# A change to a kernel

A Trainium2 kernel in raw Bass. Each change is traced through the code before it is run; then its result is given, and at the end why.

## The inputs

From the reference program:

~~~python
D_MODEL = 1024
BATCH = 1
SEQ = 256
DEPTH = 2
N_A_LAYERS = DEPTH // 2
N_B_LAYERS = DEPTH - N_A_LAYERS
RMS_EPS = 1e-6
RET_HEADS = D_MODEL // 256
RET_QK_DIM = D_MODEL // RET_HEADS
RET_V_DIM = 2 * D_MODEL // RET_HEADS
RET_IN_WIDTH = 6 * D_MODEL
RET_CHUNK = 128
RET_ROT_BASE = 10000.0
GN_EPS = 1e-6
ATT_HEADS = 16
ATT_HEAD_DIM = D_MODEL // ATT_HEADS
DIL_GROUPS = ((128, 1), (512, 4), (2048, 16))
N_GROUPS = 3
ATT_BLOCK = 128
ROPE_THETA = 500000.0
ROPE_DIMS = ATT_HEAD_DIM // 4
Q_WIDTH = N_GROUPS * ATT_HEADS * ATT_HEAD_DIM
D_FF = 2816
CONV_WIDTH = 3
MEM_LEN = 256
EPS = 1e-6
GLA_HEADS = 4
GLA_DV = 96
GLA_DK = 48
GLA_QK = GLA_HEADS * GLA_DK
GLA_WIDTH = GLA_HEADS * GLA_DV
GLA_GATE_RANK = 16
GLA_TAU = 16.0
GLA_CHUNK = 64
CONV_WIDTH_2 = 256
CONV_K = 3
MLA_HEADS = 6
MLA_NOPE = 64
MLA_ROPE = 32
MLA_V = 64
MLA_Q_RANK = 256
MLA_KV_RANK = 256
MLA_WIDTH = MLA_HEADS * MLA_V
ROPE_BASE = 10000.0
Q_BLOCK = 128
D_MIX = GLA_WIDTH + CONV_WIDTH_2 + MLA_WIDTH
def setup_inputs(seed=0):
    out = dict(first_inputs(seed))
    for name, value in second_inputs(seed + 1).items():
        if name != "x":
            out[name + "_2"] = value
    return out
def setup_inputs(seed=0):
    import zlib
    import numpy as np
    out = dict(_drawn_inputs(seed))
    spreads = {}
    factors = {'kv_norm': 3.264,
     'norm_ffn_post': 2.89,
     'ffn_conv_b': 2.833,
     'norm_mix_2': 4.492,
     'gla_b_gate_2': 44.078,
     'gla_norm_2': 64.0,
     'mla_q_norm_2': 8.0,
     'mla_kv_norm_2': 8.0,
     'norm_xattn_2': 29.041,
     'norm_mem_2': 27.652,
     'norm_final_2': 7.945}
    for name, (base, spread) in spreads.items():
        noise = np.random.default_rng([zlib.crc32(name.encode()), seed]).standard_normal(out[name].shape)
        drawn = base * np.exp(spread * noise) if base else spread * noise
        out[name] = __import__('jax').numpy.asarray(drawn.astype(out[name].dtype))
    for name, factor in factors.items():
        out[name] = (out[name] * factor).astype(out[name].dtype)
    return out
~~~

## The kernel

This version passes the check below. Parts that the changes do not touch are left out, as marked.

~~~python
from contextlib import ExitStack
import numpy as np
import concourse.bass as bass
from concourse import mybir
ALU = mybir.AluOpType
ACT = mybir.ActivationFunctionType
F32 = mybir.dt.float32
F32R = mybir.dt.float32r
I32 = mybir.dt.int32
AX_X = mybir.AxisListType.X
P = 128
SEQ = 256
NT = SEQ // P
D = 1024
KD = D // P
DEPTH = 2
RET_HEADS, RET_QK, RET_V = 4, 256, 512
RET_KT = RET_HEADS * RET_V // P
ATT_HEADS, ATT_HD, GROUPS = 16, 64, ((128, 1), (512, 4), (2048, 16))
NG = len(GROUPS)
# ... lines 21 to 28 left out
D_FF = 2816
# ... lines 30 to 33 left out
GLA_H, GLA_DK, GLA_DV, GLA_C, GLA_RANK, GLA_TAU = 4, 48, 96, 64, 16, 16.0
GQK, GV = GLA_H * GLA_DK, GLA_H * GLA_DV
NCHUNK = SEQ // GLA_C
CONV = 256
MLA_H, NOPE, MROPE, MV = 6, 64, 32, 64
MQK = NOPE + MROPE
MLA_W = MLA_H * MV
# ... lines 41 to 44 left out
MIX_TILES = (0, 1, 2, 5, 6, 7, 3, 4)
NEG = -1.0e30
SPLITS = (GQK, GQK, GV, GLA_RANK, GV, CONV, CONV, CONV, CONV, RANK, RANK, MROPE, MLA_W)
CUT = np.cumsum((0,) + SPLITS)
# ... lines 49 to 54 stand in the diff
    for h in range(RET_HEADS):
        blocks.append(("block", "ret_w_in", 0, np.concatenate([r(RET_QK) + h * RET_QK, r(RET_QK) + D + h * RET_QK]), r(KD)))
        blocks.append(("block", "ret_w_in", 0, r(RET_V) + 2 * D + h * RET_V, r(KD)))
        blocks.append(("block", "ret_w_in", 0, r(RET_V) + 4 * D + h * RET_V, r(KD)))
    blocks.append(("out", "ret_w_out", 0, r(D), r(RET_KT)))
    def ffn(layer):
        for i in range(FF_TILES):
            cols = np.concatenate([r(P) + i * P + half * D_FF for half in range(2)])
            blocks.append(("block", "ffn_w_up", layer, cols, r(KD)))
# ... lines 64 to 68 left out
    for b in range(PAIRS):
        cols = np.concatenate([r(ATT_HD) + g * gw + (2 * b + h) * ATT_HD for h in range(2) for g in range(NG)])
        blocks.append(("block", "att_w_kv", None, cols, r(KD)))
        blocks.append(("block", "att_w_kv", None, cols + NG * gw, r(KD)))
        blocks.append(("block", "att_w_q", 0, cols, r(KD)))
# ... lines 74 to 78 left out
    for l in range(DEPTH):
        blocks.append(("block", "mem_wk_2", l, mem, r(KD)))
        for cols in (part(9, 10), part(0, 1, 3), part(2)):
# ... lines 82 to 86 left out
        for cols in (part(11, 12), part(4), pairs(5, 7), pairs(6, 8)):
            blocks.append(("block", "w_in_2", l, cols, r(KD)))
# ... lines 89 to 93 left out
def chunk_plan():
    chunks, starts, at = [], [], 0
    for kind, name, layer, cols, ks in weight_blocks():
        step = 2 if kind == "out" else KD if len(cols) * KD == CW else 4
        for k in range(0, len(ks), step):
            chunks.append((name, layer, cols, ks[k:k + step]))
            starts.append(at)
            at += P * len(ks[k:k + step]) * len(cols)
# ... lines 102 to 108 stand in the diff
    COLS[_name] = _at
    _at += _n
NCOLS = _at
def shape_tables():
# ... lines 113 to 115 left out
    ident = np.eye(P, dtype=f)
# ... lines 117 to 122 left out
    ret = np.concatenate(decay + [cos, cos, sin, sin], axis=1)
    place = np.concatenate([n[t::NT] for t in range(NT)])
# ... lines 125 to 133 left out
    def by_token(t):
        t = np.concatenate([t, t], axis=1).astype(f)[place].reshape(NT, P, 1, ROPE_DIMS)
        return np.broadcast_to(t, (NT, P, ITEMS, ROPE_DIMS)).transpose(1, 0, 2, 3).reshape(P, -1)
    dil = np.concatenate(masks + [by_token(np.cos(ang)), by_token(np.sin(ang))], axis=1)
    causal = [np.where((tok[:, None] + qt * P) >= np.arange((qt + 1) * P)[None, :], f(0), f(NEG)).astype(f) for qt in range(NT)]
    same = (tok[:, None] // GLA_C) == (tok[None, :] // GLA_C)
    upto = (same & (tok[:, None] <= tok[None, :])).astype(f)
    after = (same & (tok[:, None] > tok[None, :])).astype(f)
# ... lines 142 to 148 stand in the diff
    ctx = ExitStack()
    with ctx:
        def sb(name, shape, dt=F32):
            return ctx.enter_context(nc.sbuf_tensor(name, shape, dt))
        def sem(name):
            return ctx.enter_context(nc.semaphore(name))
        raw = sb("raw", [P, RAW, CW])
        whi = sb("whi", [P, RING, CW], F32R)
        wlo = sb("wlo", [P, RING, CW], F32R)
        x = sb("x", [P, NT, D])
        xn = sb("xn", [P, NT, D])
        ahl = sb("ahl", [P, KD, 2, SEQ], F32R)
        ahi, alo = ahl[:, :, 0, :], ahl[:, :, 1, :]
        bhi = sb("bhi", [P, 2 * KD, SEQ], F32R)
        blo = sb("blo", [P, 2 * KD, SEQ], F32R)
        ident = sb("ident", [P, P])
        cols = sb("cols", [P, NCOLS])
        gain_row = sb("gain_row", [P, D])
        tables = sb("tables", [P, 2048])
        wgate = sb("wgate", [GLA_RANK + 1, DEPTH * GQK])
        rope_c = sb("rope_c", [P, NT, MLA_H, MROPE])
        rope_s = sb("rope_s", [P, NT, MLA_H, MROPE])
        stat = sb("stat", [P, 96])
# ... lines 172 to 174 left out
        sq_sum, rstd, var_eps, half = stat[:, 0:8], stat[:, 8:16], stat[:, 16:24], stat[:, 24:32]
        mx, nmx, den, rden = stat[:, 32:34], stat[:, 34:36], stat[:, 36:38], stat[:, 38:40]
        bn6 = stat[:, 40:52].rearrange("p (t c) -> p t c", t=NT)
        mv = stat[:, 52:56].rearrange("p (t c) -> p t c", t=NT)
        posf = stat[:, 56:58]
        dec = stat[0:GLA_DK, 60:68]
        ones = stat[:, 70:71]
# ... lines 182 to 188 stand in the diff
        acc = bank[:, :, :].rearrange("p (t n) c -> p t (n c)", t=NT)
        def cut(at, *shape):
            n = int(np.prod(shape))
# ... lines 192 to 243 left out
        ocat = xn[:, :, 0:768]
        causal = tables[:, 0:384]
        upto, after = tables[:, 384:512], tables[:, 512:640]
# ... lines 247 to 250 left out
        e_kT = tables[:, 1024:2048].rearrange("p (h m) -> p h m", h=MEM_H)
        e_v = gain_row[:, :].rearrange("p (t c) -> p t c", t=NT)
        e_qT = cut(4096, MEM_H, SEQ)
# ... lines 254 to 260 stand in the diff
        tables_in = sem("tables_in")
        small_in = sem("small_in")
        gain_in = sem("gain_in")
        mem_in_sem = sem("mem_in")
        w_landed = [sem(f"w_landed{i}") for i in range(RAW)]
        hi_ready, lo_ready, chunk_used = sem("hi_ready"), sem("lo_ready"), sem("chunk_used")
# ... lines 267 to 297 left out
        class Walk:
# ... lines 299 to 307 left out
            def next_block(self, reader):
                p = self.block % 2
                before = dict(self.by[p])
# ... lines 311 to 316 stand in the diff
            return ATT_HEADS + (l + 1) * MLA_H + l * MEM_H
        post_scratch = cut(10000, NT, D)
        def mix_base(l):
            return RET_HEADS + ATT_HEADS + (l + 1) * MLA_H + l * MEM_H
# ... lines 321 to 334 stand in the diff
                if rounds >= 2:
                    with sp.Fori(0, rounds) as i:
                        for m in range(RAW):
                            load(c + m, i * RAW, i * (RAW * P * width[c]))
# ... lines 339 to 342 left out
            for t in range(NT):
                sp.wait_ge(x_ready, NT * 4 + t + 1)
                sp.dma_start(out[t * P:(t + 1) * P, :], xn[:, t, :]).then_inc(stored, 16)
            sp.wait_ge(stored, 16 * NT)
        @block.gpsimd
# ... lines 348 to 353 stand in the diff
            pool.wait_ge(pool_init, 3)
            def inverse_root(out, n, signal, key):
                pool.wait_ge(rstd_step, w.up("step"))
                pool.tensor_tensor(out, var_eps[:, 0:n], half[:, 0:n], ALU.pow).then_inc(signal, 1)
# ... lines 358 to 366 left out
            def ffn_rsqrt():
                for t in range(NT):
# ... lines 369 to 371 left out
                    pool.tensor_tensor(x_rstd[:, t:t + 1], x_var[:, t:t + 1], half[:, 0:1], ALU.pow).then_inc(x_rstd_ready, 1)
# ... lines 373 to 386 left out
            def load_gain(row):
                pool.dma_start(gain_row[:, :], rows_in[row].partition_broadcast(P)).then_inc(gain_in, 16)
# ... lines 389 to 397 left out
            pool.dma_start(tables[:, 0:NT * DIL_W + 2 * DIL_ROPE], dil_in).then_inc(tables_in, 16)
# ... lines 399 to 408 left out
            pool.dma_start(tables[:, 0:656], sec_in).then_inc(tables_in, 16)
# ... lines 410 to 421 left out
            for l in range(DEPTH):
# ... lines 423 to 429 left out
                for f in range(2):
                    pool.tensor_scalar(c_o[:, f, :], c_u[:, f, :], cols[:, cw + f * 3 + 2:cw + f * 3 + 3], None, ALU.mult).then_inc(conv_pool, 1)
# ... lines 432 to 448 left out
            pool.wait_ge(mixed, mix_base(DEPTH - 1) + MEM_H)
# ... lines 450 to 452 left out
        def _(pe):
# ... lines 454 to 458 left out
            def begin_block(reader):
                p, _, before = w.next_block(reader)
# ... lines 461 to 469 left out
            def tokens(reader, hi, lo, k0=0, lhs_ready=None, between=(), tile=in_order):
# ... lines 471 to 475 left out
                between = list(between)
                while k < left:
                    c = w.chunk
                    pe.wait_ge(lo_ready, c + 1)
                    slot = c % RING
                    for s in range(len(ks)):
                        if lhs_ready is not None and s % 2 == 0:
                            lhs_ready(k, k + 2)
                        sl = slice(s * wd, (s + 1) * wd)
                        for t in range(NT):
                            mm = product(pair[:, p, t, 0:wd], tile(hi[:, k0 + k, :], t), tile(lo[:, k0 + k, :], t),
                                         whi[:, slot, sl], wlo[:, slot, sl], k == 0, k == left - 1)
# ... lines 488 to 490 left out
                        if s % 2 and between:
                            between.pop(0)()
                    w.chunk += 1
            def features(reader, hi, lo, k0=0, lhs_ready=None, between=()):
                p = begin_block(reader)
# ... lines 496 to 504 stand in the diff
                            sl = slice(s * 512 + f * P, s * 512 + (f + 1) * P)
                            kk = k0 + k + s
                            mm = product(pair[:, p, f // 2, (f % 2) * SEQ:(f % 2 + 1) * SEQ],
                                         whi[:, slot, sl], wlo[:, slot, sl], hi[:, kk, :], lo[:, kk, :],
                                         k + s == 0 and f % 2 == 0, k + s == KD - 1)
                        if s == 3:
                            mm.then_inc(chunk_used, 1)
                        if s % 2 and between:
                            between.pop(0)()
                    w.chunk += 1
            def up_tile(lhs_ready=None, between=(), merged=True):
                p = begin_block("v")
                between = list(between)
                c = w.chunk
                pe.wait_ge(lo_ready, c + 1)
                slot = c % RING
                for k in range(KD):
                    if lhs_ready is not None and k % 2 == 0:
# ... lines 523 to 536 left out
            def to_model(hi, lo, tiles, first, last, into=None, between=(), tile_ready=None):
                between = list(between)
                c = w.chunk
                pe.wait_ge(lo_ready, c + 1)
# ... lines 541 to 569 left out
            def nothing():
# ... lines 571 to 577 left out
            def loaded(t, k):
                if k == 0:
                    pe.wait_ge(x_in_sem[t], 16)
# ... lines 581 to 601 left out
            def mem_turn(l, half):
# ... lines 603 to 605 left out
                for g in range(2):
                    for i in range(2):
                        k = 4 * half + 2 * g + i
                        for t in range(NT):
                            mm = pe.transpose(pair[:, p, g, (i * NT + t) * P:(i * NT + t + 1) * P],
                                              memx[l][:, t, k * P:(k + 1) * P], ident[:, :])
                    mm.then_inc(mem_turned, 1)
            def spread_rows():
                pe.wait_ge(x_rstd_ready, w.up("x_rstd", NT))
                for t in range(NT):
                    mm = pe.matmul(bank[:, 0, t * P:(t + 1) * P], x_rstd[:, t:t + 1].to_broadcast([P, P]), ident[:, :], start=True, stop=True)
                mm.then_inc(rstd_spread, 1)
                w.up("spread")
            def spread_phases():
                pe.wait_ge(q_lo, 2)
                pe.wait_ge(x_rstd_ready, w.up("x_rstd", NT))
                phase = ident[:, :].rearrange("p (j t) -> p j t", t=NT)
                for t in range(NT):
                    rows = slice(t * P // NT, (t + 1) * P // NT)
                    for f in range(NT):
# ... lines 626 to 632 stand in the diff
                pe.wait_ge(rotated, 2 * (h + 1))
                if h:
                    pe.wait_ge(turned_lo, w.at("turn"))
# ... lines 636 to 650 left out
            def ret_turn(h):
                pe.wait_ge(z_ready, h + 1)
                turn(r_z, (0, 1), bank[:, 3, :])
                turn(r_z, (2, 3), bank[:, 0, :])
# ... lines 655 to 661 stand in the diff
                p = (w.block - 1) % 2
                r_vpair[h] = (p, w.by[p]["a"])
                if h:
                    ret_mix(h - 1)
                tokens("a", ahi, alo)
# ... lines 667 to 672 left out
            for i in range(RET_KT // 2):
                pe.wait_ge(turned_lo, base + i + 1)
                to_model(bhi, blo, (2 * i, 2 * i + 1), i == 0, i == RET_KT // 2 - 1, into)
                follow.get(i, nothing)()
            def ffn(l):
                ready = turn_rows(added)
# ... lines 679 to 693 left out
            def dil_turn(b):
# ... lines 695 to 698 left out
                for r in range(3):
                    for i in range(2):
                        src, tile = (d_k, 2 * r + i) if 2 * r + i < 3 else (d_q, 2 * r + i - 3)
# ... lines 702 to 755 left out
            ready = turn_rows(added)
# ... lines 757 to 791 left out
            for l in range(DEPTH):
                ready = []
# ... lines 794 to 798 left out
                ready = ready[0]
# ... lines 800 to 934 left out
                ready = []
# ... lines 936 to 938 left out
                ready = ready[0]
# ... lines 940 to 966 left out
                for half in range(2):
                    for i in range(2):
                        c = w.chunk + i
                        pe.wait_ge(lo_ready, c + 1)
# ... lines 971 to 990 left out
                for h in range(2):
                    mem_pturn(h)
                    if h == 0:
                        if l + 1 < DEPTH:
# ... lines 995 to 1007 left out
                to_model(bhi, blo, (2, 3), False, True, into)
            assert w.chunk == NCH
        @block.scalar
# ... lines 1011 to 1019 stand in the diff
                    act.wait_ge(w_landed[n % RAW], 16 * (n // RAW + 1))
                    if n >= RING:
                        act.wait_ge(chunk_used, n - RING + 1)
                    act.activation(whi[:, n % RING, 0:width[n]], raw[:, n % RAW, 0:width[n]], ACT.Copy).then_inc(hi_ready, 1)
                    split[0] += 1
            def used(k):
                for _ in range(k):
                    split_hi(w.chunk)
                    w.chunk += 1
                act.wait_ge(chunk_used, w.chunk)
# ... lines 1030 to 1032 left out
            def catch_up():
                split_hi(w.chunk - 1)
            def row_square(t, wait):
                wait(t)
                act.activation(xn[:, t, :], x[:, t, :], ACT.Square, accum_out=x_sq[:, t:t + 1]).then_inc(x_ssq, 1)
            def row_squares(wait):
                for t in range(NT):
                    row_square(t, wait)
            def added(t):
                act.wait_ge(x_ready, w.up("x"))
            def post_squares(in_pairs=False):
                first, last = (pair[:, w.next_block("v")[0], :, :] if in_pairs else bank[:, 2 * t:2 * t + 2, :] for t in range(NT))
                scratch = post_scratch[:, :, :].rearrange("p t (n c) -> p t n c", n=2)
                act.wait_ge(half_summed, w.up("half"))
                act.activation(scratch[:, 0, :, :], first, ACT.Square, accum_out=sq_sum[:, 0:1]).then_inc(ssq_ready, 1)
                act.wait_ge(half_summed, w.up("half"))
# ... lines 1049 to 1052 left out
            def turn_out(dst, tiles, gain, src=None):
                g = w.up("turn") - 1
                act.wait_ge(turned, g + 1)
                for i, k in enumerate(tiles):
                    for hi, gcol in zip(dst, gain):
                        mm = act.activation(hi[0][:, hi[1] + k, :], src[:, i * SEQ:(i + 1) * SEQ], ACT.Copy,
                                            scale=1.0 if gcol is None else cols[:, gcol + k:gcol + k + 1])
                mm.then_inc(turned_hi, 1)
            def rows_out(dst, gain):
                for g in range(KD // 2):
                    turn_out(dst, (2 * g, 2 * g + 1), gain, bank[:, g, :])
            def read_block(dst, cs=None, func=ACT.Copy, scale=None):
                p, n, _ = w.next_block("a")
                wd = 512 if cs is None else cs
                if scale is None:
                    ins = act.activation(dst, pair[:, p, :, 0:wd], func)
                else:
                    for t in range(NT):
                        ins = act.activation(dst[:, t, :], pair[:, p, t, 0:wd], func, scale=scale[:, t:t + 1])
                ins.then_inc(drained_a[p], 1)
            def spread_row(squared=False):
                act.wait_ge(rstd_spread, w.up("spread"))
                if squared:
                    act.activation(rstd_sq, bank[:, 0, 0:SEQ], ACT.Square).then_inc(act_step, 1)
# ... lines 1077 to 1089 stand in the diff
                    turn_out([(bhi, k0)], tiles, [COLS["ret_gn_gain"] + k0], bank[:, b, :])
# ... lines 1091 to 1099 stand in the diff
                    act.wait_ge(mixed, h - 1)
                read_block(r_v[h % 2], scale=x_rstd)
                used(1)
# ... lines 1103 to 1111 left out
            used(RET_KT // 2 - 6)
            passed()
            post_squares(in_pairs=True)
            def mem_out(l, half):
                p, n, _ = w.next_block("v")
                for g in range(2):
                    act.wait_ge(mem_turned, w.up("mem"))
                    for i in range(2):
                        k = 4 * half + 2 * g + i
                        gc = COLS["norm_mem_2"] + l * KD + k
                        ins = act.activation(bhi[:, KD + k, :], pair[:, p, g, i * SEQ:(i + 1) * SEQ], ACT.Copy, scale=cols[:, gc:gc + 1])
                    ins.then_inc(mem_hi, 1)
            def ffn(l):
# ... lines 1125 to 1130 left out
                def gv_high(i):
                    act.activation(bhi[:, i % KD, :], f_gv[i % 2], ACT.Copy).then_inc(gv_hi, 1)
                for i in range(FF_TILES):
                    j = i // 2
                    passed()
                    p, n, _ = w.next_block("v")
                    if i < FF_TILES - 1:
                        act.activation(f_cross[i % 2], pair[:, p, :, SEQ:2 * SEQ], ACT.Copy).then_inc(cross_out, 1)
# ... lines 1139 to 1142 left out
                    elif i < FF_TILES - 1:
                        at = fc + i * 4
                        act.wait_ge(gate_scaled, w.up("gate"))
                        act.activation(f_conv[i % 2], f_gate[i % 2], ACT.Identity,
                                       bias=cols[:, at + 3:at + 4], scale=cols[:, at + 2:at + 3]).then_inc(conv_base, 1)
# ... lines 1148 to 1176 left out
            for k in range(KD):
                if k % 2 == 0:
                    act.wait_ge(turned_lo, w.at("turn") - KD // 2 + k // 2 + 1)
                ins = act.activation(ahi[:, k, :], bank[:, k // 2, (k % 2) * SEQ:(k % 2 + 1) * SEQ], ACT.Copy,
                               scale=cols[:, COLS["norm_mix_pre"] + KD + k:COLS["norm_mix_pre"] + KD + k + 1])
                if k % 2:
                    ins.then_inc(q_hi, 1)
            row_squares(added)
            def qk_copy(b):
                for r in range(3):
                    act.wait_ge(qk_turned, 3 * b + r + 1)
                    act.activation(d_t[:, 2 * r:2 * r + 2, :], bank[:, r, :], ACT.Copy).then_inc(qk_out, 1)
# ... lines 1189 to 1194 left out
            def dil_pt(b, h):
                n = 2 * b + h
                act.wait_ge(p_turned, n + 1)
                act.activation(d_pt[n % 2][:, 0:DIL_W], bank[:, 0, 0:DIL_W], ACT.Copy).then_inc(pt_act, 1)
            for b in range(PAIRS):
# ... lines 1200 to 1206 left out
                if b == 0:
                    act.wait_ge(rstd_spread, w.up("spread"))
                    act.activation(ph_rstd, bank[:, 0, 0:NT], ACT.Copy).then_inc(spread_out, 1)
# ... lines 1210 to 1240 left out
            def summed(t):
                if t == 1:
                    w.chunk += 1
                p, n, _ = w.next_block("v")
                act.wait_ge(drained_v[p], n)
            for l in range(DEPTH):
# ... lines 1247 to 1252 left out
                p, n, _ = w.next_block("a")
                act.activation(e_kT.rearrange("p (a b) m -> p a (b m)", a=2), pair[:, p, :, :], ACT.Copy).then_inc(drained_a[p], 1)
# ... lines 1255 to 1260 left out
                p, n, _ = w.next_block("v")
# ... lines 1262 to 1275 left out
                act.activation(g_lr[0:GLA_RANK, :], bank[0:GLA_RANK, 2, 0:SEQ], ACT.Copy).then_inc(gla_act, 1)
# ... lines 1277 to 1292 left out
                p, n, _ = w.next_block("a")
                kv = pair[:, p, :, 0:3 * P].rearrange("p t (h d) -> p t h d", h=3)
                for t in range(NT):
                    act.activation(m_k[:, t, 0:3, 0:NOPE], kv[:, t, :, 0:NOPE], ACT.Copy).then_inc(act_step, 1)
                for t in range(NT):
                    ins = act.activation(m_v[:, t, 0:3 * MV].rearrange("p (h d) -> p h d", h=3), kv[:, t, :, NOPE:P], ACT.Copy)
                    ins.then_inc(drained_a[p] if t == NT - 1 else act_step, 1)
# ... lines 1300 to 1313 left out
                act.activation(g_qT[0:GLA_DK].rearrange("p h s -> p (h s)"),
                               bank[0:GLA_DK, 0:2, :].rearrange("p a b -> p (a b)"), ACT.Copy).then_inc(gla_act, 1)
                catch_up()
                passed()
                p, n, _ = w.next_block("a")
                for t in range(NT):
                    act.activation(m_kr[:, t, :], pair[:, p, t, 0:MROPE], ACT.Copy, scale=x_rstd[:, t:t + 1]).then_inc(act_step, 1)
                for t in range(NT):
                    ins = act.activation(m_sgm[:, t, :], pair[:, p, t, MROPE:MROPE + MLA_W], ACT.Silu, scale=x_rstd[:, t:t + 1])
                ins.then_inc(drained_a[p], 1)
# ... lines 1324 to 1326 left out
                act.activation(ocat[:, :, 0:GV], bank[:, 1:3, 0:GV], ACT.Copy).then_inc(gla_act, 1)
# ... lines 1328 to 1330 left out
                def mla(g):
                    if 0 <= g - 2 < MLA_H:
                        h = g - 2
                        act.wait_ge(p_turned, mla_at(l) + h + 1)
                        act.activation(m_pt[h % 2], bank[:, 2, 0:384], ACT.Copy).then_inc(pt_act, 1)
                    if g < MLA_H:
                        act.wait_ge(qk_turned, 3 * PAIRS + l * MLA_H + g + 1)
                        act.activation(m_t[g % 2][0:MQK, :], bank[0:MQK, 0, :], ACT.Copy).then_inc(qk_out, 1)
# ... lines 1339 to 1344 left out
                def mix_out(g):
                    tiles, gains = mix_tiles[g]
                    act.wait_ge(turned, w.up("turn"))
                    for i in range(2):
                        ins = act.activation(bhi[:, tiles[i], :], bank[:, g, i * SEQ:(i + 1) * SEQ], ACT.Copy,
                                             scale=1.0 if gains[i] is None else cols[:, gains[i]:gains[i] + 1])
                    ins.then_inc(turned_hi, 1)
# ... lines 1352 to 1354 left out
                act.activation(warm, ones, ACT.Exp).then_inc(act_step, 1)
                for g in range(1, 9, 2):
# ... lines 1357 to 1362 left out
                    if g == 3:
                        p, n, _ = w.next_block("v")
                        act.activation(c_c, pair[:, p, :, 0:SEQ], ACT.Copy).then_inc(conv_act, 1)
# ... lines 1366 to 1368 left out
                p, n, _ = w.next_block("v")
# ... lines 1370 to 1375 left out
                act.activation(bhi[:, 3:5, :], c_o, ACT.Copy).then_inc(conv_hi, 1)
# ... lines 1377 to 1383 left out
                p, n, _ = w.next_block("a")
                act.activation(e_v, pair[:, p, :, :], ACT.Copy).then_inc(drained_a[p], 1)
                catch_up()
                p, n, _ = w.next_block("a")
# ... lines 1388 to 1390 left out
                act.activation(e_q[:, 0, :], pair[:, p, 0, :], ACT.Copy).then_inc(qh_out, 1)
# ... lines 1392 to 1399 left out
                def mem_pt(h):
                    act.wait_ge(p_turned, eb_pt(l) + h + 1)
                    act.activation(e_pt[h % 2].rearrange("p a b -> p (a b)"), bank[:, 2, :], ACT.Copy).then_inc(pt_act, 1)
                def mem_head(h):
                    act.wait_ge(mixed, mix_base(l) + h + 1)
                    act.activation(bhi[:, h, :], bank[:, 3, 0:SEQ], ACT.Copy).then_inc(gv_hi, 1)
                act.activation(warm, ones, ACT.Exp).then_inc(act_step, 1)
# ... lines 1407 to 1410 left out
                act.activation(e_q[:, 1, :], pair[:, p, 1, :], ACT.Copy).then_inc(drained_a[p], 1)
                for h in range(MEM_H):
                    if l + 1 < DEPTH and h < 2:
# ... lines 1414 to 1420 left out
                passed()
                catch_up()
            row_squares(summed)
# ... lines 1424 to 1430 stand in the diff
                    dve.wait_ge(hi_ready, n + 1)
                    dve.tensor_tensor(wlo[:, n % RING, 0:width[n]], raw[:, n % RAW, 0:width[n]],
                                      whi[:, n % RING, 0:width[n]].bitcast(F32), ALU.subtract).then_inc(lo_ready, 1)
                    split[0] += 1
            def used(k):
                for _ in range(k):
                    split_lo(w.chunk)
                    w.chunk += 1
                dve.wait_ge(chunk_used, w.chunk)
# ... lines 1440 to 1442 left out
            def catch_up():
                split_lo(w.chunk - 1)
            def step(ins):
                ins.then_inc(dve_step, 1)
                dve.wait_ge(dve_step, w.up("step"))
            def low_half(lo, src, hi, gcol):
# ... lines 1449 to 1451 left out
            def turn_out(dst, tiles, gain, src):
                dve.wait_ge(turned_hi, w.up("turn"))
                for i, k in enumerate(tiles):
                    for (hi, lo, k0), gcol in zip(dst, gain):
                        ins = low_half(lo[:, k0 + k, :], src[:, i * SEQ:(i + 1) * SEQ], hi[:, k0 + k, :],
                                       None if gcol is None else gcol + k)
                ins.then_inc(turned_lo, 1)
            def rows_out(dst, gain):
                for g in range(KD // 2):
                    turn_out(dst, (2 * g, 2 * g + 1), gain, bank[:, g, :])
            def add_post(in_pairs=False):
# ... lines 1463 to 1467 left out
                for t in range(NT):
                    if in_pairs:
                        p, n, _ = w.next_block("v")
# ... lines 1471 to 1485 left out
                dve.scalar_tensor_tensor(x[:, 0, :], xn[:, 0, :], rstd[:, 0:1], x[:, 0, :], ALU.mult, ALU.add).then_inc(x_ready, 1)
# ... lines 1487 to 1490 left out
                dve.scalar_tensor_tensor(x[:, 1, 0:D // 2], xn[:, 1, 0:D // 2], rstd[:, 1:2], x[:, 1, 0:D // 2], ALU.mult, ALU.add).then_inc(x_half, 1)
                dve.wait_ge(*done[1])
                dve.scalar_tensor_tensor(x[:, 1, D // 2:D], xn[:, 1, D // 2:D], rstd[:, 1:2], x[:, 1, D // 2:D], ALU.mult, ALU.add).then_inc(x_ready, 1)
            def add_product():
                xh = x[:, :, :].rearrange("p t (n c) -> p t n c", n=2)
                p, n, _ = w.next_block("v")
                dve.wait_ge(half_summed, w.up("half"))
                dve.tensor_tensor(xh[:, 0, :, :], xh[:, 0, :, :], pair[:, p, :, :], ALU.add).then_inc(drained_v[p], 1)
                p, n, _ = w.next_block("v")
                dve.wait_ge(half_summed, w.up("half"))
# ... lines 1501 to 1508 left out
            def mem_out(l, half):
                p, n, _ = w.next_block("v")
                for g in range(2):
                    dve.wait_ge(mem_hi, w.up("mem"))
                    for i in range(2):
# ... lines 1514 to 1522 stand in the diff
                    dve.wait_ge(scored, h - 1)
                for b in range(2):
                    dve.tensor_tensor(r_c[:, b, :], pair[:, p, b, :], rcos, ALU.mult).then_inc(dve_step, 1)
                    ins = dve.tensor_tensor(r_s[:, b, :], pair[:, p, b, :], rsin, ALU.mult)
                    ins.then_inc(dve_step if b == 0 else drained_v[p], 1)
# ... lines 1528 to 1530 left out
                dve.tensor_tensor(o[:, :, 0:SEQ], r_c[:, :, 0:SEQ], r_s[:, :, SEQ:512], ALU.subtract).then_inc(rotated, 1)
# ... lines 1532 to 1538 left out
            def ret_norm(h, g_at):
# ... lines 1540 to 1550 left out
                for t in range(NT):
                    dve.tensor_scalar(r_z[:, t, :], bank[:, 1 + t, :], mv[:, t, 0:1], rstd[:, t:t + 1], ALU.subtract, ALU.mult).then_inc(dve_step, 1)
# ... lines 1553 to 1556 left out
            def ret_out(h):
                k0 = 4 * h
                for tiles, b in (((0, 1), 3), ((2, 3), 0)):
                    turn_out([(bhi, blo, k0)], tiles, [COLS["ret_gn_gain"] + k0], bank[:, b, :])
# ... lines 1561 to 1571 stand in the diff
                used(2)
                w.next_block("a")
                if h:
                    ret_norm(h - 1, g_at[h - 1])
                used(2)
                p, n, _ = w.next_block("a")
# ... lines 1578 to 1586 left out
            used(RET_KT // 2 - 6)
# ... lines 1588 to 1608 left out
            def ffn(l):
# ... lines 1610 to 1612 left out
                def gv_low(i):
                    dve.wait_ge(gv_hi, w.up("gv"))
                    dve.tensor_tensor(blo[:, i % KD, :], f_gv[i % 2], bhi[:, i % KD, :].bitcast(F32), ALU.subtract).then_inc(gv_lo, 1)
                for i in range(FF_TILES):
                    passed()
                    p, n, _ = w.next_block("v")
# ... lines 1619 to 1638 left out
                    dve.scalar_tensor_tensor(cv[:, 2:SEQ], gate[:, 0:SEQ - 2], cols[:, at:at + 1], cv[:, 2:SEQ], ALU.mult, ALU.add).then_inc(conv_done, 1)
# ... lines 1640 to 1661 left out
            for k in range(KD):
                dve.wait_ge(q_hi, k // 2 + 1)
                low_half(alo[:, k, :], bank[:, k // 2, (k % 2) * SEQ:(k % 2 + 1) * SEQ], ahi[:, k, :],
                         COLS["norm_mix_pre"] + KD + k).then_inc(q_lo, 1)
            def rope(buf, p, n):
# ... lines 1667 to 1672 left out
                dve.tensor_tensor(v[:, :, 0:h], d_rc[:, :, 0:h], d_rs[:, :, h:2 * h], ALU.subtract).then_inc(roped, 1)
# ... lines 1674 to 1701 left out
            def dil_out(b, h):
# ... lines 1703 to 1705 left out
                for t in range(NT):
                    ins = dve.tensor_scalar(d_o[:, t, (2 * b + h) * ATT_HD:(2 * b + h + 1) * ATT_HD],
                                            bank[:, 3, t * ATT_HD:(t + 1) * ATT_HD], rden[:, t:t + 1], None, ALU.mult)
                    ins.then_inc(head_done if t == NT - 1 else dve_step, 1)
                w.up("step")
            dve.wait_ge(tables_in, 16)
            def dil_osplit(b):
                dve.wait_ge(o_turned, b + 1)
                place = lambda rows: rows.rearrange("p (j t) -> p t j", t=NT)
                src = bank[:, 3, SEQ:2 * SEQ].rearrange("p (t j) -> p t j", t=NT)
                dve.tensor_copy(place(bhi[:, KD + b, :]), src).then_inc(dve_step, 1)
                dve.wait_ge(dve_step, w.up("step"))
                dve.tensor_tensor(place(blo[:, KD + b, :]), src, place(bhi[:, KD + b, :].bitcast(F32)), ALU.subtract).then_inc(o_split, 1)
            for b in range(PAIRS):
# ... lines 1720 to 1726 left out
                p, n, _ = w.next_block("a")
# ... lines 1728 to 1742 left out
                p, n, _ = w.next_block("a")
# ... lines 1744 to 1762 left out
            for l in range(DEPTH):
# ... lines 1764 to 1773 left out
                p, n, _ = w.next_block("v")
                w.up("ssq", 2 * NT)
                dve.wait_ge(rstd_ready, w.up("rstd"))
                for s in range(2):
                    for t in range(NT):
                        i = s * NT + t
                        sl = slice(s * RANK, (s + 1) * RANK)
                        ins = dve.tensor_scalar(m_cn[:, t, sl], pair[:, p, t, sl], rstd[:, i:i + 1], x_rstd[:, t:t + 1], ALU.mult, ALU.mult)
                ins.then_inc(drained_v[p], 1)
# ... lines 1783 to 1803 left out
                dve.tensor_tensor(g_la, g_la, g_e, ALU.subtract).then_inc(gla_dve, 1)
# ... lines 1805 to 1809 left out
                p, n, _ = w.next_block("v")
# ... lines 1811 to 1813 left out
                for t in range(NT):
                    ins = dve.tensor_copy(m_v[:, t, 3 * MV:6 * MV].rearrange("p (h d) -> p h d", h=3), kv[:, t, :, NOPE:P])
                    ins.then_inc(drained_v[p] if t == NT - 1 else dve_step, 1)
# ... lines 1817 to 1848 left out
                K = slice(0, GLA_DK)
                dve.tensor_copy(g_st[K, 0, :], bank[K, 2, 0:GV]).then_inc(gla_dve, 1)
                dve.wait_ge(gla_dve, gd + 9)
                for c, bk in ((1, 3), (2, 0)):
                    for h in range(GLA_H):
                        hs = slice(h * GLA_DV, (h + 1) * GLA_DV)
                        ins = dve.scalar_tensor_tensor(g_st[K, c, hs], g_st[K, c - 1, hs], dec[:, (c - 1) * GLA_H + h:(c - 1) * GLA_H + h + 1],
                                                       bank[K, bk, hs], ALU.mult, ALU.add)
                        if h < GLA_H - 1:
                            ins.then_inc(dve_step, 1)
                        else:
                            ins.then_inc(gla_dve, 1)
# ... lines 1861 to 1868 left out
                dve.tensor_tensor(m_kr[:, :, 0:h2], kc[:, :, 0:h2], ks[:, :, h2:], ALU.subtract).then_inc(dve_step, 1)
# ... lines 1870 to 1877 left out
                def gla_norm():
# ... lines 1879 to 1881 left out
                    for t in range(NT):
                        ins = dve.tensor_reduce(sq_sum[:, t * GLA_H:(t + 1) * GLA_H], g_sq[:, t, :].rearrange("p (h d) -> p h d", h=GLA_H), AX_X, ALU.add)
                        ins.then_inc(gla_dve if t == 0 else var_ready, 1)
# ... lines 1885 to 1893 left out
                def mla(g):
                    if 0 <= g - 3 < MLA_H:
                        h = g - 3
                        dve.wait_ge(mixed, RET_HEADS + mla_at(l) + h + 1)
                        for t in range(NT):
                            sl = slice(h * MV, (h + 1) * MV)
                            ins = dve.scalar_tensor_tensor(ocat[:, t, GV + h * MV:GV + (h + 1) * MV], bank[:, 3, t * MV:(t + 1) * MV],
                                                           rden[:, t:t + 1], m_sgm[:, t, sl], ALU.mult, ALU.mult)
                            ins.then_inc(head_done if t == NT - 1 else dve_step, 1)
# ... lines 1903 to 1912 left out
                def mix_out(g):
                    tiles, gains = mix_tiles[g]
                    dve.wait_ge(turned_hi, w.up("turn"))
                    for i in range(2):
                        ins = low_half(blo[:, tiles[i], :], bank[:, g, i * SEQ:(i + 1) * SEQ], bhi[:, tiles[i], :], gains[i])
                    ins.then_inc(turned_lo, 1)
                gcol = COLS["gla_norm_2"] + l * 3
                mix_tiles = (((0, 1), (gcol, gcol + 1)), ((2, 5), (gcol + 2, None)), ((6, 7), (None, None)))
                for g in range(1, 9, 2):
# ... lines 1922 to 1932 left out
                    if g == 3:
                        p, n, _ = w.next_block("v")
# ... lines 1935 to 1939 left out
                p, n, _ = w.next_block("v")
# ... lines 1941 to 1947 left out
                dve.tensor_tensor(blo[:, 3:5, :], c_o, bhi[:, 3:5, :].bitcast(F32), ALU.subtract).then_inc(conv_lo, 1)
# ... lines 1949 to 1968 left out
                def mem_head(h):
                    dve.wait_ge(gv_hi, w.up("gv"))
                    dve.tensor_tensor(blo[:, h, :], bank[:, 3, 0:SEQ], bhi[:, h, :].bitcast(F32), ALU.subtract).then_inc(gv_lo, 1)
# ... lines 1972 to 1998 left out
            for t in range(NT):
                dve.wait_ge(x_rstd_ready, NT * (4 + 2 * DEPTH) + t + 1)
                dve.scalar_tensor_tensor(xn[:, t, :], x[:, t, :], x_rstd[:, t:t + 1], gain_row[:, :], ALU.mult, ALU.mult).then_inc(x_ready, 1)
def kernel(**inputs):
# ... lines 2003 to 2007 left out
    for (name, layer, cs, ks), at in zip(chunks, starts):
        m = a[name] if layer is None else a[name][layer]
        m = m.reshape(-1, P, m.shape[1])[ks][:, :, cs].transpose(1, 0, 2)
        stream[at:at + m.size] = m.ravel()
    tile = lambda v: np.asarray(v).reshape(-1, P).T
    ff = np.stack([*a["ffn_conv_w"].transpose(1, 0, 2), a["ffn_conv_b"]], axis=-1)
# ... lines 2014 to 2020 stand in the diff
    rows = np.stack([post[0], ffp[0], post[1], ffp[1], a["norm_final_2"]])
    gate = np.concatenate([a["gla_w_gate_2"], a["gla_b_gate_2"][:, None, :]], axis=1).transpose(1, 0, 2).reshape(GLA_RANK + 1, -1)
    ident, ret, dil, sec = shape_tables()
    arrays = {"x_d": a["x"][0], "wstream_d": stream, "cols_d": cols, "rows_d": rows, "gate_d": gate, "mem_d": a["mem_2"][0],
              "pos_d": a["positions_2"].reshape(NT, P).T, "ident_d": ident, "ret_d": ret, "dil_d": dil, "sec_d": sec}
# ... lines 2026 to 2029 left out
    hybrid_stack(nc, *args)
    r = run(nc, [arrays], core_ids=[0])
    return np.asarray(r.results[0]["out_d"])[None]
~~~

## The check

Each version is built for the chip and then run in the instruction-level simulator with its race detector on. The run must end, and the outputs must be finite and agree with the reference within bounds. A version can fail by a data race, a semaphore race, a deadlock, NaN or inf, wrong values, a read of memory that it has not written, or a refusal by the build. The simulator fills memory that was never written with NaN and refuses most reads of bytes that still belong to an earlier tile.

## Change 1, to the kernel above

~~~diff
--- before.py
+++ after.py
@@ -49,6 +49,8 @@
 CW = 2048
 RAW = 3
 RING = 3
+FIRST_PARTS = ((0, 512, 1024, CW), (0, 1024, CW))
+WARM_UP = 12
 def weight_blocks():
     r = np.arange
     blocks = []
@@ -102,7 +104,7 @@
     return chunks, starts, at
 COLS = {}
 _at = 0
-for _name, _n in (("kv_norm", KD), ("norm_mix_pre", DEPTH * KD), ("norm_ffn_pre", DEPTH * KD), ("ret_gn_gain", RET_KT),
+for _name, _n in (("norm_mix_pre", DEPTH * KD), ("kv_norm", KD), ("norm_ffn_pre", DEPTH * KD), ("ret_gn_gain", RET_KT),
                   ("norm_mix_2", DEPTH * KD), ("norm_xattn_2", DEPTH * KD), ("norm_mem_2", DEPTH * KD),
                   ("gla_norm_2", DEPTH * 3), ("mla_q_norm_2", DEPTH * 2), ("mla_kv_norm_2", DEPTH * 2),
                   ("ffn_conv", DEPTH * FF_TILES * 4), ("conv_w_2", DEPTH * 2 * 3)):
@@ -142,7 +144,7 @@
     inv = (f(1.0) / (f(10000.0) ** (np.arange(0, MROPE, 2, dtype=f) / f(MROPE)))).astype(f)
     sec = np.concatenate(causal + [upto, after, np.broadcast_to(inv, (P, MROPE // 2))], axis=1)
     return ident, np.ascontiguousarray(ret), np.ascontiguousarray(dil), np.ascontiguousarray(sec)
-def hybrid_stack(nc, x_in, wstream, cols_in, rows_in, gate_in, mem_in, pos_in, ident_in, ret_in, dil_in, sec_in, out):
+def hybrid_stack(nc, x_in, wstream, cols_d, rows_in, gate_in, mem_in, pos_in, ident_d, ret_in, dil_in, sec_in, out):
     chunks, starts, _ = chunk_plan()
     NCH = len(chunks)
     width = [len(c[2]) * len(c[3]) for c in chunks]
@@ -182,7 +184,7 @@
         x_sq, x_rstd, ph_rstd = stat[:, 78:80], stat[:, 80:82], stat[:, 82:84]
         q_scale, q_nscale = stat[:, 84:86], stat[:, 86:88]
         x_var, ffn_eps = stat[:, 88:90], stat[:, 90:92]
-        warm = stat[:, 76:77]
+        warm, warm_v = stat[:, 76:77], stat[:, 77:78]
         mem_sq, mem_rstd = stat[:, 72:74], stat[:, 74:76]
         pair = ctx.enter_context(nc.psum_tensor("pair", [P, 2, 2, 512], F32))
         bank = ctx.enter_context(nc.psum_tensor("bank", [P, 4, 512], F32))
@@ -254,7 +256,9 @@
         e_p = [cut(5120 + i * 512, NT, MEM_LEN) for i in range(2)]
         e_pt = [cut(6144 + i * 512, 2, SEQ) for i in range(2)]
         x_in_sem = [sem(f"x_in{t}") for t in range(NT)]
-        consts_in = sem("consts_in")
+        ident_in, mix_gain_in, cols_in_sem, seeded = sem("ident_in"), sem("mix_gain_in"), sem("cols_in"), sem("seeded")
+        part_in = [sem(f"part_in{i}") for i in range(sum(len(ps) - 1 for ps in FIRST_PARTS))]
+        part_hi, part_lo = sem("part_hi"), sem("part_lo")
         ret_tables_in = sem("ret_tables_in")
         half_summed = sem("half_summed")
         mem_ssq, mem_rstd_ready, mem_normed = sem("mem_ssq"), sem("mem_rstd_ready"), sem("mem_normed")
@@ -311,6 +315,8 @@
                 self.block += 1
                 self.by[p][reader] += 1
                 return p, self.by[p][reader], before
+        def part_count(c, at):
+            return sum(len(ps) - 1 for ps in FIRST_PARTS[:c]) + FIRST_PARTS[c].index(at) + 1
         def mla_at(l):
             return ATT_HEADS + l * (MLA_H + MEM_H)
         def eb_pt(l):
@@ -321,14 +327,21 @@
         block = ctx.enter_context(nc.Block())
         @block.sync
         def _(sp):
+            sp.dma_start(ident[:, :], ident_d).then_inc(ident_in, 16)
             for t in range(NT):
                 sp.dma_start(x[:, t, :], x_in[t * P:(t + 1) * P, :]).then_inc(x_in_sem[t], 16)
+            n = 0
+            for c, cuts in enumerate(FIRST_PARTS):
+                src = wstream[starts[c]:starts[c] + P * width[c]].rearrange("(p n) -> p n", p=P)
+                for a, b in zip(cuts, cuts[1:]):
+                    sp.dma_start(raw[:, c, a:b], src[:, a:b]).then_inc(part_in[n], 16)
+                    n += 1
             def load(c, ahead=0, offset=0):
                 if c >= RAW:
                     sp.wait_ge(lo_ready, ahead + (c - RAW + 1))
                 src = wstream[bass.ds(offset + starts[c], P * width[c])].rearrange("(p n) -> p n", p=P)
                 sp.dma_start(raw[:, c % RAW, 0:width[c]], src).then_inc(w_landed[c % RAW], 16)
-            c = 0
+            c = len(FIRST_PARTS)
             while c < NCH:
                 same = next((n for n in range(c, NCH) if width[n] != width[c]), NCH) - c
                 rounds = same // RAW if c >= RAW else 0
@@ -348,6 +361,7 @@
         def _(pool):
             w = Walk()
             mem_rows = mem_in.rearrange("(t p) d -> p t d", p=P)
+            pool.memset(xn[:, 0, 0:P], 1.0).then_inc(seeded, 1)
             pool.memset(half, -0.5).then_inc(pool_init, 1)
             pool.memset(ones, 1.0).then_inc(pool_init, 1)
             pool.memset(g_lr[0:GLA_RANK + 1, :], 1.0).then_inc(pool_init, 1)
@@ -496,9 +510,12 @@
                 between = list(between)
                 for k in range(0, KD, 4):
                     c = w.chunk
-                    pe.wait_ge(lo_ready, c + 1)
+                    if c >= len(FIRST_PARTS):
+                        pe.wait_ge(lo_ready, c + 1)
                     slot = c % RING
                     for s in range(4):
+                        if c < len(FIRST_PARTS) and s * 512 in FIRST_PARTS[c]:
+                            pe.wait_ge(part_lo, part_count(c, s * 512))
                         if lhs_ready is not None and s % 2 == 0:
                             lhs_ready(k + s, k + s + 2)
                         for f in range(4):
@@ -626,7 +643,10 @@
                         mm = pe.matmul(bank[rows, 0, f:f + 1], phase[:, :, f], x_rstd[:, t:t + 1], start=True, stop=True)
                 mm.then_inc(rstd_spread, 1)
                 w.up("spread")
-            pe.wait_ge(consts_in, 32)
+            pe.wait_ge(seeded, 1)
+            for _ in range(WARM_UP):
+                pe.matmul(bank[:, 0, 0:P], xn[:, 0, 0:P], xn[:, 0, 0:P], start=True, stop=True)
+            pe.wait_ge(ident_in, 16)
             ready = turn_rows(loaded)
             def ret_scores(h):
                 q, k = r_qk[h % 2][:, 0, :], r_qk[h % 2][:, 1, :]
@@ -655,7 +675,7 @@
                 w.up("turn", 2)
             r_vpair = {}
             for h in range(RET_HEADS):
-                features("v", ahi, alo, lhs_ready=ready, between=() if h else [spread_rows])
+                features("v", ahi, alo, lhs_ready=ready, between=() if h else [nothing, nothing, nothing, spread_rows])
                 if h:
                     ret_scores(h - 1)
                 tokens("a", ahi, alo)
@@ -1011,9 +1031,16 @@
         def _(act):
             w = Walk()
             act.wait_ge(pool_init, 3)
-            act.dma_start(ident[:, :], ident_in).then_inc(consts_in, 16)
-            act.dma_start(cols[:, :], cols_in).then_inc(consts_in, 16)
-            split = [0]
+            act.dma_start(cols[:, 0:DEPTH * KD], cols_d[:, 0:DEPTH * KD]).then_inc(mix_gain_in, 16)
+            split = [len(FIRST_PARTS)]
+            def first_hi(c, i):
+                a, b = FIRST_PARTS[c][i:i + 2]
+                act.wait_ge(part_in[part_count(c, a) - 1], 16)
+                ins = act.activation(whi[:, c, a:b], raw[:, c, a:b], ACT.Copy)
+                ins.then_inc(part_hi, 1)
+                if b == CW:
+                    act.wait_ge(part_hi, part_count(c, a))
+                    act.activation(warm, half[:, 0:1], ACT.Copy).then_inc(hi_ready, 1)
             def split_hi(c):
                 while split[0] <= min(c + RING, NCH - 1):
                     n = split[0]
@@ -1077,13 +1104,24 @@
                 act.activation(rstd_row[:, :], bank[:, 0, 0:SEQ], ACT.Copy).then_inc(spread_out, 1)
             def x_scale_ready():
                 act.wait_ge(x_rstd_ready, w.up("x_rstd", NT))
-            row_squares(lambda t: act.wait_ge(x_in_sem[t], 16))
-            split_hi(-RING)
+            def first_rows(g):
+                turn_out([(ahi, 0)], (2 * g, 2 * g + 1), [COLS["norm_mix_pre"]], bank[:, g, :])
+            first_hi(0, 0)
+            act.wait_ge(mix_gain_in, 16)
+            first_rows(0)
+            first_hi(0, 1)
+            first_hi(0, 2)
+            first_rows(1)
+            first_rows(2)
+            first_rows(3)
+            first_hi(1, 0)
+            first_hi(1, 1)
+            act.dma_start(cols[:, DEPTH * KD:], cols_d[:, DEPTH * KD:]).then_inc(cols_in_sem, 16)
             act.dma_start(tables[:, :], ret_in).then_inc(ret_tables_in, 16)
             act.dma_start(wgate[:, :], gate_in).then_inc(small_in, 16)
             act.dma_start(posi[:, :], pos_in).then_inc(small_in, 16)
-            act.wait_ge(consts_in, 32)
-            rows_out([(ahi, 0)], [COLS["norm_mix_pre"]])
+            row_squares(lambda t: act.wait_ge(x_in_sem[t], 16))
+            act.wait_ge(cols_in_sem, 16)
             def ret_out(h):
                 k0 = 4 * h
                 for tiles, b in (((0, 1), 3), ((2, 3), 0)):
@@ -1091,9 +1129,9 @@
             x_scale_ready()
             for h in range(RET_HEADS):
                 used(1)
+                used(1)
                 if h == 0:
                     spread_row()
-                used(1)
                 w.next_block("v")
                 used(2)
                 if h >= 2:
@@ -1424,7 +1462,7 @@
         @block.vector
         def _(dve):
             w = Walk()
-            split = [0]
+            split = [len(FIRST_PARTS)]
             def split_lo(c):
                 while split[0] <= min(c + RING, NCH - 1):
                     n = split[0]
@@ -1514,9 +1552,26 @@
                         k = 4 * half + 2 * g + i
                         ins = low_half(blo[:, KD + k, :], pair[:, p, g, i * SEQ:(i + 1) * SEQ], bhi[:, KD + k, :], COLS["norm_mem_2"] + l * KD + k)
                 ins.then_inc(drained_v[p], 1)
-            split_lo(-RING)
-            dve.wait_ge(consts_in, 32)
-            rows_out([(ahi, alo, 0)], [COLS["norm_mix_pre"]])
+            def first_lo(c, i):
+                a, b = FIRST_PARTS[c][i:i + 2]
+                n = part_count(c, a)
+                dve.wait_ge(part_hi, n)
+                dve.tensor_tensor(wlo[:, c, a:b], raw[:, c, a:b], whi[:, c, a:b].bitcast(F32), ALU.subtract).then_inc(part_lo, 1)
+                if b == CW:
+                    dve.wait_ge(part_lo, n)
+                    dve.tensor_copy(warm_v, half[:, 0:1]).then_inc(lo_ready, 1)
+            def first_rows(g):
+                turn_out([(ahi, alo, 0)], (2 * g, 2 * g + 1), [COLS["norm_mix_pre"]], bank[:, g, :])
+            first_lo(0, 0)
+            first_rows(0)
+            first_lo(0, 1)
+            first_lo(0, 2)
+            first_rows(1)
+            first_rows(2)
+            first_rows(3)
+            first_lo(1, 0)
+            first_lo(1, 1)
+            dve.wait_ge(cols_in_sem, 16)
             def rotate(h):
                 p, n, _ = w.next_block("v")
                 if h >= 2:
@@ -1561,11 +1616,11 @@
             dve.wait_ge(ret_tables_in, 16)
             for h in range(RET_HEADS):
                 used(1)
+                used(1)
                 if h == 0:
                     turning = tables[:, 1024:2048].rearrange("p (a s) -> p a s", a=4)
                     dve.wait_ge(spread_out, w.up("spread"))
                     step(dve.tensor_tensor(turning, turning, rstd_row[:, :].unsqueeze(1).to_broadcast([P, 4, SEQ]), ALU.mult))
-                used(1)
                 rotate(h)
                 if h:
                     ret_decay(h - 1)
@@ -2014,7 +2069,7 @@
     ff = ff.reshape(DEPTH, FF_TILES, P, 4).transpose(2, 0, 1, 3).reshape(P, -1)
     cw = a["conv_w_2"].reshape(DEPTH, 3, 2, P).transpose(3, 0, 2, 1).reshape(P, -1)
     gla = np.broadcast_to(a["gla_norm_2"][:, None, :], (DEPTH, GLA_H, GLA_DV))
-    cols = np.concatenate([tile(a["kv_norm"]), tile(a["norm_mix_pre"]), tile(a["norm_ffn_pre"]), tile(a["ret_gn_gain"]),
+    cols = np.concatenate([tile(a["norm_mix_pre"]), tile(a["kv_norm"]), tile(a["norm_ffn_pre"]), tile(a["ret_gn_gain"]),
                            tile(a["norm_mix_2"]), tile(a["norm_xattn_2"]), tile(a["norm_mem_2"]), tile(gla),
                            tile(a["mla_q_norm_2"]), tile(a["mla_kv_norm_2"]), ff, cw], axis=1)
     post, ffp = a["norm_mix_post"], a["norm_ffn_post"]
~~~

### Trace

1. The diff, hunk by hunk.
 - Constants: `FIRST_PARTS` cuts chunk 0 into (0,512), (512,1024), (1024,2048) and chunk 1 into two halves; `WARM_UP = 12`.
 - `COLS`: `norm_mix_pre` moves ahead of `kv_norm`; the last hunk does the same to the host array.
 - Signature renames: `cols_d`, `ident_d`.
 - `warm_v = stat[:, 77:78]` is new.
 - Semaphores: `consts_in` goes; `ident_in`, `mix_gain_in`, `cols_in_sem`, `seeded`, five `part_in`, `part_hi`, `part_lo` come.
 - `part_count` is added.
 - Sync: ident load, then x, then five part loads into `raw[:, 0]` and `raw[:, 1]`; the general loop starts at `c = len(FIRST_PARTS)`.
 - Pool: memset of `xn[:, 0, 0:P]`.
 - PE: `features` waits on `part_lo` for chunks 0 and 1; 12 warm-up matmuls into bank 0; `spread_rows` becomes the fourth `between` entry.
 - Scalar: `first_hi`, interleaved `first_rows`, const DMAs split, `split = [2]`, row squares later, `spread_row` after the second `used(1)`.
 - Vector: `first_lo`, `first_rows`, `split = [2]`, the table scaling moves after the second `used(1)`.

2. Column layout. `norm_mix_pre` has DEPTH*KD = 16 columns at 0, and `cols[:, 0:DEPTH * KD]` loads exactly those. `kv_norm` follows at 16 in both the table and the host concatenation. The first gains are read by Scalar after `act.wait_ge(mix_gain_in, 16)`. Vector reads them in `turn_out` after `turned_hi`, which Scalar raises after that wait. The rest is covered by `cols_in_sem` on both engines. Closed.

3. Warm-up. Who writes `xn[:, 0, 0:P]` before the matmuls read it? Pool memsets it with `seeded`, and PE waits `seeded` 1. The 12 matmuls write bank 0 columns 0 to 127, and the transposes into the same bank follow on the same engine; the Trainium skill's PSUM page says PSUM writes land in issue order. Scalar overwrites `xn` in `row_squares` only after `first_rows(3)` waited on `turned`, a PE increment after the warm-up. Closed.

4. Part counts. part_count(0,0)=1, (0,512)=2, (0,1024)=3, (1,0)=4, (1,1024)=5. `first_hi(c, i)` waits on `part_in[0..4]` in order and raises `part_hi` to 5; `first_lo` waits for 1 to 5 and raises `part_lo` to 5. In `features`, chunk 0 has s*512 = 0, 512, 1024 in the cuts, so PE waits for 1, 2, 3; s=3 lies in the third part. Chunk 1 waits 4 at s=0 and 5 at s=2. The bytes are covered.

5. `hi_ready` and `lo_ready`. Each of chunks 0 and 1 adds one through the small copy into `warm` or `warm_v`, after a wait for the last part count. So `lo_ready` is 2 after both chunks, and chunk n still means n + 1. `half` is read by Scalar after `pool_init` 3, and by Vector after `part_hi`, which follows that wait. Closed. `stat[:, 77:78]` overlaps none of the printed slices (76:77, 78:80); lines 172 to 174 are left out.

6. Start order. Is there a cycle between PE and Scalar in the opening? PE's `loaded` transposes need x and ident, which Sync loads unconditionally. Scalar's `first_rows(g)` needs `turned` g+1; Vector follows with `turned_lo`; PE `features` uses `ready` and `part_lo`. `spread_rows` is popped at s=3 of chunk 1, the fourth odd s. It needs `x_rstd_ready`, which comes through Pool from the row squares, and Scalar reaches those without needing a used chunk. By then bank 0 has been read by both `first_rows(0)` calls. No cycle here.

7. Landing semaphores. The parts are issued with `.then_inc(part_in[n], 16)` only. The old loop started at `c = 0` and gave `w_landed[0]` and `w_landed[1]` their first 16 through `load(0)` and `load(1)`. Now `c = len(FIRST_PARTS)` = 2, so the first increments are:
 - load(2): `w_landed[2]` = 16.
 - load(3): waits `lo_ready` 1, then `w_landed[0]` = 16.
 - load(4): waits `lo_ready` 2, then `w_landed[1]` = 16.
 - load(5): waits `lo_ready` 3, then `w_landed[2]` = 32.
 - load(6): waits `lo_ready` 4, would bring `w_landed[0]` = 32.
 The waiting side is not in the diff: `act.wait_ge(w_landed[n % RAW], 16 * (n // RAW + 1))`. For n = 2 it asks `w_landed[2]` >= 16, met. For n = 3 it asks `w_landed[0]` >= 16 * 2 = 32.

8. Can anything else supply the missing 16? Among printed lines `w_landed` is incremented only in `load`. load(6) is the next one on slot 0. Whether it comes from the `Fori` or from a plain call, its wait is 4: with c = 3, i = 1, m = 0, `ahead + (c - RAW + 1)` = 3 + 1 = 4. The first two `lo_ready` counts are the copies, the third is chunk 2. The fourth is chunk 3's subtraction on Vector, which waits `hi_ready` 4, which Scalar raises only after the `w_landed[0]` >= 32 wait. That is a closed cycle: Scalar waits for load(6), Sync for `lo_ready` 4, Vector for `hi_ready` 4.

9. Is that wait reached? Scalar's first `used(1)` calls `split_hi(0)`, whose loop runs while split[0] <= min(0 + 3, NCH - 1) = 3, so n = 2 and then n = 3. Before it Scalar passes `cols_in_sem` and `x_scale_ready()`, both satisfiable. At n = 3 it blocks for ever at value 16. PE finishes chunks 0 and 1, runs chunk 2 if its block waits allow, and stops at `lo_ready` 4. The out stores need all of this, so the run never ends. Chunk 4 would hit the same fault on `w_landed[1]`.

10. Remaining places. Slot reuse: load(3) overwrites `raw[:, 0]` after `lo_ready` 1, itself after `part_lo` 3, so both reads are done. Moving `spread_row` after the second `used(1)` puts it behind `chunk_used` 2, which PE raises in chunk 1 at s=3 before popping `spread_rows`, with no dependence back. The vector table scaling after `spread_out` likewise is consistent, though Scalar never gets there.

11. Weighing. The column move, parts and warm-up close under their waits. The landing count does not: chunk 0 no longer adds to `w_landed[0]` while the wait for chunk 3 still demands 32. It occurs on every schedule and is met in the first `used(1)`; no race was found before it. The forecast is a hang.

Verdict before the run: it deadlocks (chance of passing: 3 in 100).

### Result

The version deadlocked.

~~~text
DeadlockException: Deadlock detected!
simulate(): machine quiescent with 43 timeline(s) still parked — deadlock:
  core 0 I-10428: parked on SemWait { wait: SyncWait { sync_type: semaphore, id: 125, ant_name: Some("hi_ready"), wait_mode: sem_ge_imm, wait_value: Some(4), wait_reg: None }, receive_overhead_ns: 7 }
  core 0 I-12766: parked on SemWait { wait: SyncWait { sync_type: semaphore, id: 126, ant_name: Some("lo_ready"), wait_mode: sem_ge_reg, wait_value: None, wait_reg: Some("SP_tmp_68") }, receive_overhead_ns: 0 }
  core 0 I-320: parked on SemWait { wait: SyncWait { sync_type: semaphore, id: 136, ant_name: Some("var_ready"), wait_mode: sem_ge_imm, wait_value: Some(1), wait_reg: None }, receive_overhead_ns: 35 }
  core 0 I-826: parked on SemWait { wait: SyncWait { sync_type: semaphore, id: 126, ant_name: Some("lo_ready"), wait_mode: sem_ge_imm, wait_value: Some(4), wait_reg: None }, receive_overhead_ns: 29 }
[cut]
~~~

## Trying a fix

Steps 7 to 9 found it: Vector is parked on `hi_ready` 4, Sync on a register count of `lo_ready`, PE on `lo_ready` 4; Scalar's line is cut. Scalar's wait must drop the 16 that slots 0 and 1 no longer receive.

~~~diff
--- before.py
+++ after.py
@@ -1045,5 +1045,5 @@
                 while split[0] <= min(c + RING, NCH - 1):
                     n = split[0]
-                    act.wait_ge(w_landed[n % RAW], 16 * (n // RAW + 1))
+                    act.wait_ge(w_landed[n % RAW], 16 * (n // RAW + int(n % RAW >= len(FIRST_PARTS))))
                     if n >= RING:
                         act.wait_ge(chunk_used, n - RING + 1)
~~~

Chunks 3 and 4 now wait for 16, chunk 2 for 16 and chunk 5 for 32, which are exactly the totals that `load` supplies. Each later load on a slot still follows the `lo_ready` of the chunk before it there, so no count is passed early. The printed order of the opening closes under its waits. The risk left is a second fault behind the hang, in a left-out consumer or in the moved row scaling; a pass is the likelier outcome. Chance of passing: 87 in 100.

The patched version passed the check.

The run confirms the recount: with Scalar's threshold lowered for slots 0 and 1, the program ends with outputs within bounds; it was not run on a chip. The patch cures the fault. It adds no order, and gives up neither the part loads nor an overlap; each wait still covers every increment its slot has then received. The missing 16 could instead be supplied on Sync's side, leaving Scalar's formula as it was.

## Why change 1 failed

The rule is in the code's own counting: the threshold `16 * (n // RAW + 1)` can be met for chunk `n` only if that chunk and every earlier chunk on its slot add 16 to `w_landed[n % RAW]`. Before the change `load` ran from `c = 0`, so each chunk did. A chip would hang too: the Trainium skill's page on debugging hangs names an unsatisfiable set of semaphore waits as a cause.

The trace in hindsight. The forecast of a hang was right, by the true cause; steps 7 and 8 decided it and hold. The failing result shows that the opening gets past chunk 2's split, as steps 6 and 9 argued. Step 2's claim on the remaining columns, step 6's claim on bank 0 and Pool, and step 5's on `stat[:, 77:78]` lean partly on left-out lines; the patched version passed with all three unchanged, so the check found no second fault there. PE's progress in step 9 was conditional on unseen block waits.

To carry over. When the first trips of a load loop are peeled off onto semaphores of their own, recount every later wait whose threshold is computed from the absolute trip number, such as `16 * (n // RAW + 1)`.
